# A change to a kernel

A Trainium2 kernel in Tile. Each change is traced through the code before it is run; then its result is given, and at the end why.

## The inputs

From the reference program:

~~~python
D_MODEL = 1024
BATCH = 1
SEQ = 256
DEPTH = 2
GRID_W = 64
CTX_LEN = 256
EPS = 1e-6
F32 = jnp.float32
A_HEADS = 8
A_KV_HEADS = 2
A_GROUP = A_HEADS // A_KV_HEADS
A_HEAD_DIM = 64
A_WINDOW = 128
A_BLOCK = 128
A_SCALE = A_HEAD_DIM ** -0.5
A_Q_W = A_HEADS * A_HEAD_DIM
A_KV_W = A_KV_HEADS * A_HEAD_DIM
ROPE_THETA = 10000.0
ROPE_AXIS_DIM = A_HEAD_DIM // 2
B_HEADS = 4
B_HEAD_DIM = 128
B_W = B_HEADS * B_HEAD_DIM
B_CONV = 5
B_CHUNK = 64
C_HEADS = 4
C_HEAD_DIM = 128
C_W = C_HEADS * C_HEAD_DIM
C_CHUNK = 64
N_BRANCH = 3
BRANCH_WIDTHS = (A_Q_W, B_W, C_W)
MIX_W = A_Q_W + B_W + C_W
D_FF = 2816
N_MOD = 9
IN_WIDTHS = (A_Q_W, A_KV_W, A_KV_W,
             3 * B_W, B_W, 2 * B_HEADS, 2 * B_HEADS,
             C_W, 2 * C_W, C_W, C_W,
             N_BRANCH * D_MODEL)
IN_W = sum(IN_WIDTHS)
kernel_name = "hybrid_gqa_deltanet_hgrn2_dit_block"
_drawn_inputs = setup_inputs
def setup_inputs(seed: int = 0) -> dict:
    key = jax.random.key(seed)
    ks = jax.random.split(key, 20)
    D = D_MODEL
    nrm = lambda k, shape, s: jax.random.normal(k, shape, F32) * s
    dt = jnp.exp(jax.random.uniform(ks[16], (DEPTH, 2, B_HEADS), F32, math.log(1e-3), math.log(1e-1)))
    return {
        "x": nrm(ks[0], (BATCH, SEQ, D), 1.0),
        "c": nrm(ks[1], (BATCH, D), 1.0),
        "ctx": nrm(ks[2], (BATCH, CTX_LEN, D), 1.0),
        "c_ctx": nrm(ks[3], (D,), 1.0),
        "w_ada": nrm(ks[4], (DEPTH, D, N_MOD * D), 0.5 * D ** -0.5),
        "b_ada": nrm(ks[5], (DEPTH, N_MOD * D), 0.02),
        "norm_g": 1.0 + nrm(ks[6], (DEPTH, 3, D), 0.02),
        "w_ffn_gu": nrm(ks[7], (DEPTH, 2, D, 2 * D_FF), D ** -0.5),
        "w_ffn_d": nrm(ks[8], (DEPTH, 2, D_FF, D), D_FF ** -0.5),
        "w_in": nrm(ks[9], (DEPTH, D, IN_W), D ** -0.5),
        "w_branch": nrm(ks[10], (DEPTH, MIX_W, D), A_Q_W ** -0.5),
        "w_out": nrm(ks[11], (DEPTH, D, D), D ** -0.5),
        "a_qk_norm": 1.0 + nrm(ks[12], (DEPTH, 2, A_HEAD_DIM), 0.02),
        "a_sink": nrm(ks[13], (DEPTH, A_HEADS), 0.5),
        "b_conv": nrm(ks[14], (DEPTH, B_CONV, 3 * B_W), B_CONV ** -0.5),
        "b_a_log": jnp.log(jax.random.uniform(ks[15], (DEPTH, 2, B_HEADS), F32, 1.0, 16.0)),
        "b_dt_bias": dt + jnp.log(-jnp.expm1(-dt)),
        "b_norm": 1.0 + nrm(ks[17], (DEPTH, B_HEAD_DIM), 0.02),
        "c_lb": nrm(ks[18], (DEPTH, 2, C_W), 0.1),
        "c_norm": 1.0 + nrm(ks[19], (DEPTH, C_HEAD_DIM), 0.02),
    }
def setup_inputs(seed=0):
    import zlib
    import numpy as np
    out = dict(_drawn_inputs(seed))
    spreads = {}
    factors = {'norm_g': 6.221,
     'a_qk_norm': 8.0,
     'a_sink': 8.0,
     'b_a_log': 4.001,
     'b_norm': 8.0,
     'c_lb': 8.0,
     'c_norm': 8.0}
    for name, (base, spread) in spreads.items():
        noise = np.random.default_rng([zlib.crc32(name.encode()), seed]).standard_normal(out[name].shape)
        drawn = base * np.exp(spread * noise) if base else spread * noise
        out[name] = jnp.asarray(drawn.astype(out[name].dtype))
    for name, factor in factors.items():
        out[name] = (out[name] * factor).astype(out[name].dtype)
    return out
~~~

## The kernel

This version passes the check below. Parts that the changes do not touch are left out, as marked.

~~~python
from collections import deque
from contextlib import ExitStack
import concourse.bass as bass
import concourse.tile as tile
from concourse import mybir
from concourse._compat import with_exitstack
F32 = mybir.dt.float32
F32R = mybir.dt.float32r
BF16 = mybir.dt.bfloat16
AF = mybir.ActivationFunctionType
ALU = mybir.AluOpType
AX = mybir.AxisListType
PSUM = bass.MemoryType.PSUM
P = 128
D = 1024
KT = D // P
S = 256
T = 2 * S
DFF = 2816
NG = DFF // P
NMOD = 9
EPS = 1e-6
HB = 4
US_B0, US_C0, US_A0 = 1.5, 0.5, 1.5
US_B1, US_C1, US_A1 = 1.5, 0.5, 1.5
PS = (4, 4)
US_F = 4.0
NEG = -1e30
O_AQ, O_AK, O_AV = 0, 512, 640
O_B, O_Z, O_BA = 768, 2304, 2816
O_CQ, O_CF, O_CI, O_CO, O_G = 2832, 3344, 4368, 4880, 5392
C_ID, C_GT, C_LE, C_LT, C_GE, C_LV, C_ROPE = 0, 128, 256, 384, 512, 640, 640 + 384
C_NF = C_ROPE + 2 * 64
C_NB = C_NF + 128
C_END = C_NB + 128
# ... lines 36 to 50 left out
        same = (j // (2 * s)) == (i // (2 * s))
# ... lines 52 to 63 left out
def kernel_body(ctx: ExitStack, tc: tile.TileContext, x, c, ctx_in, c_ctx, w_ada, b_ada, norm_g,
# ... lines 65 to 68 left out
    const = ctx.enter_context(tc.tile_pool(name="const", bufs=1))
    hpool = ctx.enter_context(tc.tile_pool(name="hpool", bufs=1))
    wpool = ctx.enter_context(tc.tile_pool(name="wpool", bufs=3))
    spool = ctx.enter_context(tc.tile_pool(name="spool", bufs=2))
    dram = ctx.enter_context(tc.tile_pool(name="dram", bufs=1, space=bass.MemoryType.DRAM))
    pm = ctx.enter_context(tc.tile_pool(name="pm", bufs=PS[0], space=PSUM))
    psmall = ctx.enter_context(tc.tile_pool(name="ps", bufs=PS[1], space=PSUM))
    phase = {}
    uid = [0]
    def nm(s):
        uid[0] += 1
        return f"{s}_{uid[0]}"
    def open_x():
        phase["x"] = ctx.enter_context(ExitStack())
        phase["xp"] = phase["x"].enter_context(tc.tile_pool(name=nm("xp"), bufs=1))
    def xtile(tag, shape=(P, T), bufs=1):
        return phase["xp"].tile(list(shape), F32, tag=tag, name=nm(tag), bufs=bufs)
    def pmm():
        return pm.tile([P, 512], F32, tag="mm", name=nm("mm"))
    def psm():
        return psmall.tile([P, 512], F32, tag="sm", name=nm("sm"))
    def dump(name, ap):
        if name in dbg:
            nc.sync.dma_start(out=dbg[name], in_=ap)
    last_of = {}
    def inorder(key, ins):
        if key in last_of:
            tc.add_manual_dep(ins.ins, last_of[key].name,
                              mybir.DependencyInfo(mybir.DependencyClass.NoSync, mybir.DependencyReason.DATA),
                              reason="slots in program order")
        last_of[key] = ins.ins
        return ins
    mm = nc.tensor.matmul
    act = nc.scalar.activation
    tt = nc.vector.tensor_tensor
    ts = nc.vector.tensor_scalar
    stt = nc.vector.scalar_tensor_tensor
    def bc(ap, axis, shape):
        return ap.unsqueeze(axis).to_broadcast(shape)
    cs = const.tile([P, C_NF], F32, name="cs")
    nc.sync.dma_start(out=cs, in_=cst[:, :C_NF])
    xrow = []
    for src in (ctx_in, x):
        rows = []
        for t in range(2):
            r = wpool.tile([P, D], F32, tag=f"w{'rl'[t]}", name=nm("xr"), padded_shape=[P, 4 * 272])
# ... lines 115 to 117 left out
    ident = cs[:, C_ID:C_ID + P]
# ... lines 119 to 121 left out
    ones = const.tile([P, P], F32, name="ones")
    nc.vector.memset(ones, 1.0)
    identb = const.tile([P, P], BF16, name="identb")
    nc.vector.tensor_copy(out=identb, in_=ident)
    negm = const.tile([P, 2, P], BF16, name="negm")
    cn = spool.tile([P, 2, P], F32, tag="adas", name=nm("cn"), bufs=1)
    nc.sync.dma_start(out=cn, in_=cst[:, C_NF:].rearrange("p (d i) -> p d i", d=2))
    nc.vector.tensor_copy(out=negm, in_=cn)
    lvmi = const.tile([P, 2, 6, 32], mybir.dt.int32, name="lvmi")
    nc.vector.tensor_copy(out=lvmi, in_=lvm)
    def transpose_to(ps, src, k=P):
        nc.tensor.transpose(ps, src, ident[:k, :k])
    vrow = const.tile([84, P], F32, name="vrow")
# ... lines 135 to 140 left out
    vec = const.tile([P, 84], F32, name="vec")
    ps = psm()
    transpose_to(ps[:, :84], vrow, 84)
    nc.vector.tensor_copy(out=vec, in_=ps[:, :84])
    bada, convw = [], []
    for L in range(2):
        r = spool.tile([72, P], F32, tag="vr", name=nm("vr"))
        nc.sync.dma_start(out=r, in_=b_ada[L].rearrange("(k p) -> k p", p=P))
        ps = psm()
        transpose_to(ps[:, :72], r, 72)
        t = const.tile([P, 72], F32, name=nm("bada"))
        nc.vector.tensor_copy(out=t, in_=ps[:, :72])
        bada.append(t)
        r = spool.tile([60, P], F32, tag="vr", name=nm("vr"))
        nc.sync.dma_start(out=r, in_=b_conv[L].rearrange("t (k p) -> (t k) p", p=P))
        ps = psm()
        transpose_to(ps[:, :60], r, 60)
        t = const.tile([P, 60], F32, name=nm("convw"))
        nc.vector.tensor_copy(out=t, in_=ps[:, :60])
        convw.append(t)
    normg = vec[:, 16:64].rearrange("p (l j k) -> p l j k", l=2, j=3)
    csil = const.tile([P, KT, 2], F32, name="csil")
    act(csil[:, :, 0], vec[:, 8:16], AF.Silu)
    act(csil[:, :, 1], vec[:, 0:8], AF.Silu)
    csp = const.tile([P, KT, 32], F32, name="csp")
# ... lines 166 to 168 left out
    lbm = const.tile([P, 4, 8], F32, name="lbm")
# ... lines 170 to 174 left out
    nc.vector.reciprocal(out=lbm[:, 3], in_=lbm[:, 3])
    lb = const.tile([P, 2, 8], F32, name="lb")
# ... lines 177 to 179 left out
    for L in range(2):
        t = const.tile([P, 152], F32, name=nm("small"))
# ... lines 182 to 188 left out
    xt = [xtile(f"x{k}") for k in range(KT)]
    for s_, src in ((0, ctx_in), (1, x)):
# ... lines 191 to 202 left out
    def wload(src, kn, tag="wr"):
        n = src.shape[1]
        r = wpool.tile([P, kn, n], F32, tag=tag, name=nm(tag), bufs=2 if tag == "wa" else 3,
                       padded_shape=[P, 4, 256 if tag == "wa" else 272])
        inorder(tag, nc.sync.dma_start(out=r, in_=src.rearrange("(k p) n -> p k n", p=P)))
        return r
    def wsplit(src, kn):
        return wparts(wload(src, kn), kn, src.shape[1])
    def wparts(r, kn, n):
        hi = wpool.tile([P, kn, n], F32R, tag="wh", name=nm("wh"), padded_shape=[P, 4, 272])
        inorder("wh", nc.scalar.copy(out=hi, in_=r))
        lo = wpool.tile([P, kn, n], F32R, tag="wl", name=nm("wl"), padded_shape=[P, 4, 272])
        inorder("wl", tt(lo, r, hi.bitcast(F32), ALU.subtract))
        return hi, lo
    def wload_parts(src):
        kt = src.shape[0] // P
        for k0 in range(0, kt, 4):
            kn = min(4, kt - k0)
            hi, lo = wsplit(src[k0 * P:(k0 + kn) * P, :], kn)
            yield [(hi[:, k], lo[:, k]) for k in range(kn)]
    def wblock(src):
        return sum(wload_parts(src), [])
    def mm3(ps, w, a, first, last):
        i = mm(ps, w[0], a[0], start=first, stop=False)
        if first:
            inorder("mm", i)
        mm(ps, w[0], a[1], start=False, stop=False)
        mm(ps, w[1], a[0], start=False, stop=last)
    mods = [const.tile([P, 72, 2], F32, name=f"mod{L}") for L in range(2)]
    modA = [const.tile([P, 3, KT, 2], F32, name=f"modA{L}") for L in range(2)]
    modG = [const.tile([P, 3, KT, 2], F32, name=f"modG{L}") for L in range(2)]
    def ada(L, m0, m1, tags=("wa",)):
        n_w = 0
        for m in range(m0, m1):
            for q in range(2):
                ps = psm()
                for hh in range(2):
                    n0 = m * D + q * 512 + hh * 256
                    w = []
                    for k0 in (0, 4):
                        w.append(wload(w_ada[L, k0 * P:(k0 + 4) * P, n0:n0 + 256], 4, tags[n_w % len(tags)]))
                        n_w += 1
                    for k in range(KT):
                        g = k % 4
                        mm(ps[32 * g:32 * g + 32, hh * 256:(hh + 1) * 256], csp[:, k], w[k // 4][:, g],
                           start=(k < 4), stop=(k >= 4))
                    if hh == 0:
                        yield 1.1
                sb = spool.tile([P, 512], F32, tag="adas", name=nm("adas"), bufs=1)
                nc.scalar.copy(out=sb, in_=ps)
                pt = psm()
                for k in range(4):
                    transpose_to(pt[:, k * P:(k + 1) * P], sb[:, k * P:(k + 1) * P])
                av = spool.tile([P, 4, 2], F32, tag="adav", name=nm("adav"))
                nc.vector.tensor_reduce(out=av, in_=pt.rearrange("p (k g s) -> p k s g", k=4, g=4)[:, :, 0:2],
                                        axis=AX.X, op=ALU.add)
                c_ = m * KT + 4 * q
                tt(mods[L][:, c_:c_ + 4], av, bc(bada[L][:, c_:c_ + 4], 2, [P, 4, 2]), ALU.add)
                if q == 0:
                    yield 1.7
            mv = mods[L][:, m * KT:(m + 1) * KT]
            j, kind = divmod(m, 3)
            if kind == 1:
                stt(modA[L][:, j], mv, 1.0, bc(normg[:, L, j], 2, [P, KT, 2]), ALU.add, ALU.mult)
            if kind == 2:
                ts(modG[L][:, j], mv, 0.5 if j != 1 else 1.0, None, ALU.mult)
            yield 1.7
    fillers = deque()
    credit = [0.0]
    class Work:
        def __init__(self, gen):
            self.gen, self.done, self.holds = gen, False, False
        def step(self):
            try:
                cost = next(self.gen)
                self.holds = cost < 0
                return abs(cost)
            except StopIteration:
                self.done, self.holds = True, False
                return 0.0
        def finish(self):
            while not self.done:
                self.step()
    def fill(us):
        credit[0] = min(credit[0] + us, 8.0)
        while fillers and credit[0] > 0:
            credit[0] -= fillers[0].step()
            if fillers[0].done:
                fillers.popleft()
    def settle():
        for w in list(fillers):
            while w.holds:
                w.step()
    def need(works):
        settle()
        for w in works:
            w.finish()
            if w in fillers:
                fillers.remove(w)
    def drive(makers, us):
        active, i = [], 0
        while active or i < len(makers):
            if i < len(makers) and (not active or (len(active) < 2 and active[-1][1])):
                active.append([makers[i](), False])
                i += 1
            for a in list(active):
                try:
                    if next(a[0]) == "mid":
                        a[1] = True
                except StopIteration:
                    active.remove(a)
            fill(us)
    ssq = [None]
    def square(k, c0):
        sq = xtile("sq", bufs=2)
        act(sq[:, c0:], xt[k][:, c0:], AF.Square)
        if k == 0:
            ssq[0] = xtile("ssq")
            nc.vector.tensor_copy(out=ssq[0][:, c0:], in_=sq[:, c0:])
        else:
            tt(ssq[0][:, c0:], ssq[0][:, c0:], sq[:, c0:], ALU.add)
    def norm(L, j, c0):
        nt = (T - c0) // P
        ps = psm()
        for t in range(nt):
            mm(ps[:, t:t + 1], ssq[0][:, c0 + t * P:c0 + (t + 1) * P], ones[:, :1], start=True, stop=True)
        v = spool.tile([P, 4], F32, tag="nv", name=nm("nv"))
        ts(v[:, :nt], ps[:, :nt], 1.0 / D, EPS, ALU.mult, ALU.add)
        nc.vector.reciprocal(out=v[:, :nt], in_=v[:, :nt])
        act(v[:, :nt], v[:, :nt], AF.Sqrt)
        dg = xtile("dg", (P, 4, P))
        tt(dg[:, :nt], bc(ident, 1, [P, nt, P]), bc(v[:, :nt], 2, [P, nt, P]), ALU.mult)
        rs = psm()
        mm(rs[:, :nt * P], ones, dg[:, :nt].rearrange("p t i -> p (t i)"), start=True, stop=True)
        h = []
        for k in range(KT):
            u = xtile("hu", bufs=2)
            tt(u[:, c0:], xt[k][:, c0:], rs[:, :nt * P], ALU.mult)
            for s_ in range(c0 // S, 2):
                sl = slice(s_ * S, (s_ + 1) * S)
                ts(u[:, sl], u[:, sl], modA[L][:, j, k, s_:s_ + 1], mods[L][:, 3 * j * KT + k, s_:s_ + 1],
                   ALU.mult, ALU.add)
            hk = hpool.tile([P, 2, T], F32R, tag=f"h{k}", name=nm("h"))
            nc.scalar.copy(out=hk[:, 0, c0:], in_=u[:, c0:])
            tt(hk[:, 1, c0:], u[:, c0:], hk[:, 0, c0:].bitcast(F32), ALU.subtract)
            h.append(hk)
        return h
    def xadd(k, ps, G, c0):
        for s_ in range(c0 // S, 2):
            sl = slice(s_ * S, (s_ + 1) * S)
            stt(xt[k][:, sl], ps[:, sl], G[:, k, s_:s_ + 1], xt[k][:, sl], ALU.mult, ALU.add)
    def ffn(L, j, f, c0, sqs, us=0.0, between=None):
        def blocks(n0):
            return [wload_parts(w_ffn_gu[L, f, :, o:o + 256]) for o in (n0, DFF + n0)]
        first = blocks(0)
        early = [next(first[0]), next(first[1]), next(first[0])]
        h = norm(L, j, c0)
        if between:
            need([Work(between)])
        if sqs is None:
            xo = xtile("xo", (P, 2, D))
        with ExitStack() as es:
            gp = es.enter_context(tc.tile_pool(name=nm("gp"), bufs=14))
            t0 = 0
            for nh in (12, 10):
                g = []
                for b in range(nh // 2):
# ... lines 370 to 372 left out
                    else:
                        wg, wu = (sum(b, []) for b in blocks(n0))
                    pg, pu = [pmm(), pmm()], [pmm(), pmm()]
                    order = [(k, w, i, ps) for k in range(KT) for w, pss in ((wg, pg), (wu, pu)) for i, ps in enumerate(pss)]
                    if not (t0 == 0 and b == 0):
                        order = [(k, w, i, pss[i]) for i in range(2) for w, pss in ((wg, pg), (wu, pu)) for k in range(KT)]
                    for k, w, i, ps in order:
                        sl = slice(i * P, (i + 1) * P)
                        mm3(ps[:, c0:], (w[k][0][:, sl], w[k][1][:, sl]), (h[k][:, 0, c0:], h[k][:, 1, c0:]),
                            k == 0, k == KT - 1)
                    for i in range(2):
                        sg = gp.tile([P, T], F32, tag="sg", name=nm("sg"), bufs=2)
                        act(sg[:, c0:], pg[i][:, c0:], AF.Silu)
                        gf = gp.tile([P, T], F32, tag="gf", name=nm("gf"), bufs=2)
                        tt(gf[:, c0:], pu[i][:, c0:], sg[:, c0:], ALU.mult)
                        gk = gp.tile([P, 2, T], F32R, tag="g", name=nm("g"))
# ... lines 389 to 391 left out
                    fill(us)
                last = t0 + nh == NG
                for mb in range(4):
                    wd = wblock(w_ffn_d[L, f, t0 * P:(t0 + nh) * P, mb * 256:(mb + 1) * 256])
                    for i in range(2):
                        ps = pmm()
                        sl = slice(i * P, (i + 1) * P)
                        for k in range(nh):
                            mm3(ps[:, c0:], (wd[k][0][:, sl], wd[k][1][:, sl]), (g[k][:, 0, c0:], g[k][:, 1, c0:]),
                                k == 0, k == nh - 1)
                        m = 2 * mb + i
                        xadd(m, ps, modG[L][:, j], c0)
                        if last and sqs:
                            square(m, c0)
                        if last and sqs is None:
                            ps = psm()
                            for t in range(2):
                                transpose_to(ps[:, t * P:(t + 1) * P], xt[m][:, S + t * P:S + (t + 1) * P])
                            nc.scalar.copy(out=xo[:, :, m * P:(m + 1) * P], in_=ps[:, :2 * P].rearrange("p (t i) -> p t i", t=2))
                    if last and sqs is None:
                        sl = slice(mb * 256, (mb + 1) * 256)
                        nc.sync.dma_start(out=out[0, :, sl].rearrange("(t p) n -> p t n", p=P), in_=xo[:, :, sl])
                t0 += nh
    def mixers(L, last):
        c0 = S if last else 0
# ... lines 417 to 419 left out
        wkv = []
        for k0 in (0, 4):
            r = wpool.tile([P, 4, 272], F32, tag="wr", name=nm("wr"))
            inorder("wr", nc.sync.dma_start(out=r[:, :, 0:256], in_=w_in[L, k0 * P:(k0 + 4) * P, O_AK:O_AK + 256].rearrange("(k p) n -> p k n", p=P)))
            inorder("wr", nc.sync.dma_start(out=r[:, :, 256:272], in_=w_in[L, k0 * P:(k0 + 4) * P, O_BA:O_BA + 16].rearrange("(k p) n -> p k n", p=P)))
            hi, lo = wparts(r, 4, 272)
            wkv += [(hi[:, k], lo[:, k]) for k in range(4)]
        h = norm(L, 1, 0)
        need([Work(ada(L, 5, 6))])
        xd = dram.tile([KT, P, T], F32, name=nm("xd"))
        for k in range(KT):
            nc.sync.dma_start(out=xd[k, :, c0:], in_=xt[k][:, c0:])
        gd = dram.tile([3, 4, P, 2, T], F32, name=nm("gd"))
        phase["x"].close()
        sm = small[L]
        es = ctx.enter_context(ExitStack())
        obp = es.enter_context(tc.tile_pool(name=nm("obp"), bufs=1))
        sub = [None, None]
        def open_pool():
            if sub[1]:
                sub[1].close()
            sub[1] = ctx.enter_context(ExitStack())
            sub[0] = sub[1].enter_context(tc.tile_pool(name=nm("bp"), bufs=2))
        def next_op():
            sub[1].close()
            sub[1] = None
            op.append(es.enter_context(tc.tile_pool(name=nm("op"), bufs=1)))
            open_pool()
        def bt(tag, shape=(P, T), dt=F32, bufs=2, pool=None):
            return (pool or sub[0]).tile(list(shape), dt, tag=tag, name=nm(tag), bufs=bufs)
        op = [es.enter_context(tc.tile_pool(name=nm("op"), bufs=1))]
        open_pool()
        def proj(col, emit, cs_=0):
            w = wblock(w_in[L, :, col:col + 256])
            for i in range(2):
                ps = pmm()
                sl = slice(i * P, (i + 1) * P)
                for k in range(KT):
                    mm3(ps[:, cs_:], (w[k][0][:, sl], w[k][1][:, sl]), (h[k][:, 0, cs_:], h[k][:, 1, cs_:]),
                        k == 0, k == KT - 1)
                emit(i, ps)
                yield (5.2 if cs_ == 0 else 2.6) * (-1 if i == 0 else 1)
        def proj_t(col, emit, tiles):
            w = wblock(w_in[L, :, col:col + 256])
            for t in tiles:
                ps = pmm()
                sl = slice(t * P, (t + 1) * P)
                for k in range(KT):
                    mm3(ps[:, :256], (h[k][:, 0, sl], h[k][:, 1, sl]), w[k], k == 0, k == KT - 1)
                emit(t, ps)
                yield 2.6 if t == tiles[-1] else -2.6
        def gates():
            for bi in (1, 2, 0):
                for q in range(4):
                    def eg(i, ps, bi=bi, q=q):
                        gt = bt("gate", pool=obp)
                        act(gt[:, c0:], ps[:, c0:], AF.Sigmoid)
                        nc.gpsimd.dma_start(out=gd[bi, q, :, i, c0:], in_=gt[:, c0:])
                    yield from proj(O_G + bi * D + q * 256, eg, c0)
        def merge(n, o):
            bi = (1, 2, 0)[n]
            ob = []
            for k in range(4):
                t = hpool.tile([P, 2, T], F32R, tag=f"h{k + 4 * (n % 2)}", name=nm("oh"))
                nc.scalar.copy(out=t[:, 0, c0:], in_=o[k][:, c0:])
                tt(t[:, 1, c0:], o[k][:, c0:], t[:, 0, c0:].bitcast(F32), ALU.subtract)
                ob.append(t)
            for q in range(4):
                gt = bt("gm", (P, 2, T))
                nc.sync.dma_start(out=gt[:, :, c0:], in_=gd[bi, q, :, :, c0:])
                n0 = q * 256
                if bi == 0:
                    r = wpool.tile([P, 4, 256], F32, tag="wr", name=nm("wr"))
                    for v in range(2):
                        nc.sync.dma_start(out=r[64 * v:64 * v + 64],
                                          in_=w_branch[L, v * 256:(v + 1) * 256, n0:n0 + 256].rearrange("(k p) n -> p k n", p=64))
                    hi, lo = wparts(r, 4, 256)
                    w = [(hi[:, k], lo[:, k]) for k in range(4)]
                else:
                    w = wblock(w_branch[L, bi * 512:(bi + 1) * 512, n0:n0 + 256])
                for i in range(2):
                    ps = pmm()
                    sl = slice(i * P, (i + 1) * P)
                    for k in range(4):
                        mm3(ps[:, c0:], (w[k][0][:, sl], w[k][1][:, sl]), (ob[k][:, 0, c0:], ob[k][:, 1, c0:]), k == 0, k == 3)
                    m = macc.get(2 * q + i)
                    if n == 0:
                        macc[2 * q + i] = m = bt(f"m{2 * q + i}", bufs=1)
                        tt(m[:, c0:], ps[:, c0:], gt[:, i, c0:], ALU.mult)
                    else:
                        tt(gt[:, i, c0:], ps[:, c0:], gt[:, i, c0:], ALU.mult)
                        nc.gpsimd.tensor_tensor(out=m[:, c0:], in0=m[:, c0:], in1=gt[:, i, c0:], op=ALU.add)
                    yield (2.6 if c0 == 0 else 1.3) * (-1 if i == 0 else 1)
        def head_out(o, gain, zs, res, scale=None):
            sqt = bt("hsq", (P, P), bufs=1)
            ss = bt("hss", (P, 4))
# ... lines 516 to 531 left out
        kraw = bt("kraw", (P, 4, P), bufs=1, pool=obp)
        av = bt("av", (P, 4, P), bufs=1, pool=obp)
        bav = bt("bav", (P, 4, 16), bufs=1)
        pkv = [pmm(), pmm(), pmm(), pmm() if PS[0] > 3 else psm()]
        for k in range(KT):
            for t in range(4):
                sl = slice(t * P, (t + 1) * P)
                mm3(pkv[t][:, :272], (h[k][:, 0, sl], h[k][:, 1, sl]), wkv[k], k == 0, k == KT - 1)
        for t, ps in enumerate(pkv):
            nc.vector.tensor_copy(out=bav[:, t], in_=ps[:, 256:272])
            nc.scalar.copy(out=kraw[:, t], in_=ps[:, 0:P])
            nc.scalar.copy(out=av[:, t], in_=ps[:, P:2 * P])
        beta = bt("beta", (P, 4, 8), bufs=1)
# ... lines 545 to 554 left out
        ps = psm()
# ... lines 556 to 591 left out
        def delta_head(hd, zs):
# ... lines 593 to 611 left out
            DT = bt("DT", (P, 2, 4, P))
# ... lines 613 to 627 left out
            U = bt("U", (P, 2, 4, P))
# ... lines 629 to 643 left out
            Y = bt("Yc", (P, 2, 4, 32))
            X = bt("Xc", (P, 2, 4, 32))
# ... lines 646 to 650 left out
            for lv in range(2, 6):
# ... lines 652 to 669 left out
                X = Xn
                Y = bt("Yc", (P, 2, 4, 32))
                nc.vector.transpose(out=f8(Y), in_=f8(X))
                yield
            YF = bt("YF", (P, 2, 4, P))
# ... lines 675 to 735 left out
            SI = bt("SI", (P, 2, 4, P), bufs=1)
# ... lines 737 to 769 left out
        def silu_emit(tag, lst):
            def emit(i, ps):
                t = bt(tag, bufs=4)
                act(t[:, c0:], ps[:, c0:], AF.Silu)
                lst.append(t)
            return emit
        o_b, o_c = [], []
        zs_b = []
        def b_proj(hp):
            for n, (col, em) in enumerate(((512, 1), (0, 0), (1024, 2))):
                yield from proj(O_B + col + hp * 256, conv_emit(em, hp))
            yield from proj(O_Z + hp * 256, silu_emit("zs", zs_b), c0)
# ... lines 782 to 786 left out
        def mk_b(hd):
            def make():
                if hd == 2:
                    need([bw])
                return delta_head(hd, zs_b[hd])
            return make
# ... lines 793 to 798 left out
            def ecv(t, ps, q=q):
                nc.scalar.copy(out=cv[:, t, q * 256:(q + 1) * 256], in_=ps[:, :256])
            need([Work(proj_t(O_CI + q * 256, ecv, range(4)))])
        def gla_head(hd, qs, fk, zs):
            KK, QQ, TT = [], [], []
# ... lines 804 to 806 left out
            def slot(d, lv):
                n = order.index((d, lv))
                if n % 4 == 0 and n // 4 == len(bank):
                    bank.append(psm().rearrange("p (l t i) -> p l t i", l=4, t=4))
                return bank[n // 4][:, n % 4]
            cc = bt("cc", (P, 4, 32))
            def take(n0, n1):
                for n in range(n0, n1):
                    d, lv = order[n]
                    if n == 0:
                        tt(cc[:, q0:], slot(0, 0)[:, q0:], bc(lvm[:, 0, 0], 1, [P, nq, 32]), ALU.mult)
                    else:
                        nc.vector.copy_predicated(out=cc[:, q0:], mask=bc(lvmi[:, d, lv], 1, [P, nq, 32]), data=slot(d, lv)[:, q0:])
            r32 = lambda b: slice(32 * b, 32 * b + 32)
            for d in range(2):
                f, K = fk[d]
                Q = bt(f"Q{d}")
# ... lines 824 to 833 left out
            for lv in range(7):
# ... lines 835 to 838 left out
                for d in range(2):
                    K, Q = KK[d], QQ[d]
# ... lines 841 to 867 left out
            TC = [TT[d][1][:, T - 8:T - 4] for d in range(2)]
# ... lines 869 to 874 left out
            SI = bt("cS", (P, 2, 4, P), bufs=1)
# ... lines 876 to 905 left out
            def eq(i, ps):
                t = bt("cq", bufs=4)
                act(t[:, c0:], ps[:, c0:], AF.Silu)
                ts(t[:, c0:], t[:, c0:], float(P) ** -0.5, None, ALU.mult)
                qss.append(t)
            yield from proj(O_CQ + hp * 256, eq, c0)
            for d in range(2):
                def ef(i, ps, d=d):
                    f, K = bt(f"cf{d}", bufs=3), bt(f"ck{d}", bufs=3)
                    act(f, ps, AF.Sigmoid)
                    act(K, ps, AF.Sigmoid, scale=-1.0)
                    if L == 1:
                        n = d * 4 + 2 * hp + i
                        l0, l1 = lb[:, 0, n:n + 1], lb[:, 1, n:n + 1]
                        ts(f, f, l1, l0, ALU.mult, ALU.add)
                        ts(K, K, l1, None, ALU.mult)
                    fks[2 * hp + i][d] = (f, K)
# ... lines 923 to 928 left out
        def mk_c(hd):
            def make():
                if hd == 2:
                    need([cw_])
                return gla_head(hd, qss[hd], fks[hd], zs_c[hd])
            return make
# ... lines 935 to 941 left out
            def eqr(t, ps, q=q):
                nc.scalar.copy(out=qraw[t][:, q * 256:(q + 1) * 256], in_=ps[:, :256])
# ... lines 944 to 952 left out
        def qk_norm(src, nh, q, t, dst):
# ... lines 954 to 969 left out
            C, S_ = rt[:, q, t - 2, 0], rt[:, q, t - 2, 1]
# ... lines 971 to 990 left out
        def prep(t):
            qn = bt("qn", (P, 4, 2, 64), bufs=1)
            qk_norm(qraw[t].rearrange("p (h e) -> p h e", h=8), 8, 0, t, qn.rearrange("p g v e -> p v g e"))
            ps = psm()
            for g in range(4):
                transpose_to(ps[:, g * P:(g + 1) * P], qn[:, g].rearrange("p v e -> p (v e)"))
            z = qz[t % 2]
            for v in range(2):
                r = slice(64 * v, 64 * v + 64)
                (nc.vector.tensor_copy if v else nc.scalar.copy)(out=z[r, v], in_=ps[r].rearrange("p (g i) -> p g i", g=4))
            tq[t] = [z, None]
        def att_heads(t, g):
            if t not in tq:
                prep(t)
            z = tq[t][0]
            nk = 4 if t >= 2 else 2
            mx = bt("amx", (P, 4, 2), bufs=4)
            sp = []
            for v in range(2):
                ps = psm()
                mm(ps[:, :nk * P], z[:, v, g], kTt[:, :nk * P], start=True, stop=(t < 2))
                if t == 2:
                    mm(ps[:, 3 * P:], identb, negm[:, 1], start=False, stop=True)
                if t == 3:
                    mm(ps[:, 2 * P:3 * P], identb, negm[:, 0], start=False, stop=True)
                nc.vector.tensor_reduce(out=mx[:, 0, v:v + 1], in_=ps[:, :nk * P], axis=AX.X, op=ALU.max)
                sp.append(ps)
            stt(mx[:, 1], mx[:, 0], 0.125, sink[:, :, g], ALU.mult, ALU.max)
            ts(mx[:, 0], mx[:, 1], -1.0, None, ALU.mult)
            tt(mx[:, 2], sink[:, :, g], mx[:, 1], ALU.subtract)
            act(mx[:, 2], mx[:, 2], AF.Exp)
            prs = []
            for v in range(2):
                pr = bt("apr", bufs=6)
                act(pr[:, :nk * P], sp[v][:, :nk * P], AF.Exp, bias=mx[:, 0, v:v + 1], scale=0.125, accum_out=mx[:, 3, v:v + 1])
                prs.append(pr)
            tt(mx[:, 2], mx[:, 2], mx[:, 3], ALU.add)
            nc.vector.reciprocal(out=mx[:, 2], in_=mx[:, 2])
            for v in range(2):
                ts(prs[v][:, :nk * P], prs[v][:, :nk * P], mx[:, 2, v:v + 1], None, ALU.mult)
            if g == 3 and t + 1 in tch:
                prep(t + 1)
            yield "mid"
            pts = []
            for v in range(2):
                ps = psm()
                for n in range(nk):
                    transpose_to(ps[:, n * P:(n + 1) * P], prs[v][:, n * P:(n + 1) * P])
                pt = bt("apt", (P, 4, P), bufs=4)
                (nc.vector.tensor_copy if v else nc.scalar.copy)(out=pt[:, :nk].rearrange("p n i -> p (n i)"), in_=ps[:, :nk * P])
                pts.append(pt)
            yield
            if g == 0:
                tq[t][1] = pmm()
            po = tq[t][1]
            for n in range(nk):
                for v in range(2):
                    mm(po[64 * v:64 * v + 64, g * P:(g + 1) * P], av[:, n, v * 64:(v + 1) * 64], pts[v][:, n],
                       start=(n == 0), stop=(n == nk - 1))
            if g == 3:
                nc.scalar.copy(out=o_a[:, :, t * P:(t + 1) * P], in_=po.rearrange("p (g i) -> p g i", g=4))
            yield
        macc = {}
        fillers.append(Work(merge(0, o_b)))
        fillers.append(Work(merge(1, o_c)))
        fillers.append(Work(ada(L, 6, 8)))
        if L == 0:
            fillers.append(Work(ada(1, 0, 2)))
        drive([lambda t=t, g=g: att_heads(t, g) for t in tch for g in range(4)], (US_A0, US_A1)[L])
        oa = [o_a[:, g] for g in range(4)]
        for i in range(4):
            dump(f"oa{L}_{i}", oa[i][:, c0:])
        need(list(fillers))
        need([Work(merge(2, oa))])
        mh = []
        for k in range(KT):
            hk = hpool.tile([P, 2, T], F32R, tag=f"h{k}", name=nm("h"))
            nc.scalar.copy(out=hk[:, 0, c0:], in_=macc[k][:, c0:])
            tt(hk[:, 1, c0:], macc[k][:, c0:], hk[:, 0, c0:].bitcast(F32), ALU.subtract)
            mh.append(hk)
# ... lines 1071 to 1073 left out
        for k in range(KT):
            xt[k] = xtile(f"x{k}")
            nc.sync.dma_start(out=xt[k][:, c0:], in_=xd[k, :, c0:])
        for q in range(4):
            w = wblock(w_out[L, :, q * 256:(q + 1) * 256])
            for i in range(2):
                ps = pmm()
                sl = slice(i * P, (i + 1) * P)
                for k in range(KT):
                    mm3(ps[:, c0:], (w[k][0][:, sl], w[k][1][:, sl]), (mh[k][:, 0, c0:], mh[k][:, 1, c0:]), k == 0, k == KT - 1)
                xadd(2 * q + i, ps, modG[L][:, 1], c0)
                square(2 * q + i, c0)
    def layer(L):
        last = L == 1
        if L == 0:
            for k in range(KT):
                square(k, 0)
            need([Work(ada(0, 0, 2, ("wa", "wa", "wr", "wh", "wl")))])
            fillers.append(Work(ada(0, 2, 5)))
        else:
            fillers.append(Work(ada(1, 3, 5)))
        ffn(L, 0, 0, 0, True, US_F, ada(1, 2, 3) if last else None)
        need(list(fillers))
        if stop == f"ffn{L}":
            return True
        mixers(L, last)
        if stop == f"mix{L}":
            return True
        ffn(L, 2, 1, S if last else 0, None if last else True, 0.0, ada(L, 8, 9))
    for L in range(2):
        for k in range(KT):
            dump(f"x{L}_{k}", xt[k])
        if layer(L):
# ... lines 1107 to 1109 left out
_INS = ['x', 'c', 'ctx', 'c_ctx', 'w_ada', 'b_ada', 'norm_g', 'w_ffn_gu', 'w_ffn_d', 'w_in', 'w_branch', 'w_out',
        'a_qk_norm', 'a_sink', 'b_conv', 'b_a_log', 'b_dt_bias', 'b_norm', 'c_lb', 'c_norm']
_OUTS = [((1, 256, 1024), 'float32')]
def kernel(**inputs):
# ... lines 1114 to 1120 left out
    for name in _INS:
        a = _np.ascontiguousarray(inputs[name])
        arrays[f"in_{name}_dram"] = a
        args.append(nc.dram_tensor(f"in_{name}_dram", a.shape, _mybir.dt.from_np(a.dtype), kind="ExternalInput").ap())
    a = consts()
    arrays["const_dram"] = a
    args.append(nc.dram_tensor("const_dram", a.shape, _mybir.dt.from_np(a.dtype), kind="ExternalInput").ap())
    for i, (shape, dtype) in enumerate(_OUTS):
        dt = _mybir.dt.from_np(_np.dtype(dtype))
        args.append(nc.dram_tensor(f"out_{i}_dram", shape, dt, kind="ExternalOutput").ap())
# ... lines 1131 to 1136 left out
~~~

## The check

Each version is built for the chip and then run in the instruction-level simulator with its race detector on. The run must end, and the outputs must be finite and agree with the reference within bounds. A version can fail by a data race, a semaphore race, a deadlock, NaN or inf, wrong values, a read of memory that it has not written, or a refusal by the build. The simulator fills memory that was never written with NaN and refuses most reads of bytes that still belong to an earlier tile. Tile gives a tile its slot at its first write; tiles of one tag take their slots in the order in which the code first writes them, while other ready work may be reordered; a deadlock over slots is found when the kernel is built. The race detector takes semaphore waits and drains, with what follows from them, as order. Queue order serves between TensorE's matmuls and transposes, except in the row-tile case below; on another engine it does not order a compute instruction's write after an earlier compute instruction's read, whatever the distance. It also counts as data races, when nothing orders them, two engines on one PSUM bank and 32-partition quadrant, reads included; two matmuls from different row tiles of one tiling mode into one bank and quadrant; and two Pool instructions in which different Q7 cores both read or both write the same 16 partitions, the cores being counted from each operand's start partition. A wait on an engine's compute instruction covers its earlier compute instructions. Most reads of SBUF or PSUM bytes last written under another tensor's name are refused, padding included.

## Change 1, to the kernel above

~~~diff
--- before.py
+++ after.py
@@ -231,41 +231,41 @@
     mods = [const.tile([P, 72, 2], F32, name=f"mod{L}") for L in range(2)]
     modA = [const.tile([P, 3, KT, 2], F32, name=f"modA{L}") for L in range(2)]
     modG = [const.tile([P, 3, KT, 2], F32, name=f"modG{L}") for L in range(2)]
-    def ada(L, m0, m1, tags=("wa",)):
+    def mods_of(m0, m1):
+        return [(m, q) for m in range(m0, m1) for q in range(2)]
+    def ada(L, parts, tags=("wa",)):
         n_w = 0
-        for m in range(m0, m1):
-            for q in range(2):
-                ps = psm()
-                for hh in range(2):
-                    n0 = m * D + q * 512 + hh * 256
-                    w = []
-                    for k0 in (0, 4):
-                        w.append(wload(w_ada[L, k0 * P:(k0 + 4) * P, n0:n0 + 256], 4, tags[n_w % len(tags)]))
-                        n_w += 1
-                    for k in range(KT):
-                        g = k % 4
-                        mm(ps[32 * g:32 * g + 32, hh * 256:(hh + 1) * 256], csp[:, k], w[k // 4][:, g],
-                           start=(k < 4), stop=(k >= 4))
-                    if hh == 0:
-                        yield 1.1
-                sb = spool.tile([P, 512], F32, tag="adas", name=nm("adas"), bufs=1)
-                nc.scalar.copy(out=sb, in_=ps)
-                pt = psm()
-                for k in range(4):
-                    transpose_to(pt[:, k * P:(k + 1) * P], sb[:, k * P:(k + 1) * P])
-                av = spool.tile([P, 4, 2], F32, tag="adav", name=nm("adav"))
-                nc.vector.tensor_reduce(out=av, in_=pt.rearrange("p (k g s) -> p k s g", k=4, g=4)[:, :, 0:2],
-                                        axis=AX.X, op=ALU.add)
-                c_ = m * KT + 4 * q
-                tt(mods[L][:, c_:c_ + 4], av, bc(bada[L][:, c_:c_ + 4], 2, [P, 4, 2]), ALU.add)
-                if q == 0:
-                    yield 1.7
-            mv = mods[L][:, m * KT:(m + 1) * KT]
+        for m, q in parts:
+            ps = psm()
+            for hh in range(2):
+                n0 = m * D + q * 512 + hh * 256
+                w = []
+                for k0 in (0, 4):
+                    w.append(wload(w_ada[L, k0 * P:(k0 + 4) * P, n0:n0 + 256], 4, tags[n_w % len(tags)]))
+                    n_w += 1
+                for k in range(KT):
+                    g = k % 4
+                    mm(ps[32 * g:32 * g + 32, hh * 256:(hh + 1) * 256], csp[:, k], w[k // 4][:, g],
+                       start=(k < 4), stop=(k >= 4))
+                if hh == 0:
+                    yield 1.1
+            sb = spool.tile([P, 512], F32, tag="adas", name=nm("adas"), bufs=1)
+            nc.scalar.copy(out=sb, in_=ps)
+            pt = psm()
+            for k in range(4):
+                transpose_to(pt[:, k * P:(k + 1) * P], sb[:, k * P:(k + 1) * P])
+            av = spool.tile([P, 4, 2], F32, tag="adav", name=nm("adav"))
+            nc.vector.tensor_reduce(out=av, in_=pt.rearrange("p (k g s) -> p k s g", k=4, g=4)[:, :, 0:2],
+                                    axis=AX.X, op=ALU.add)
+            c_ = m * KT + 4 * q
+            mv = mods[L][:, c_:c_ + 4]
+            tt(mv, av, bc(bada[L][:, c_:c_ + 4], 2, [P, 4, 2]), ALU.add)
             j, kind = divmod(m, 3)
+            kq = slice(4 * q, 4 * q + 4)
             if kind == 1:
-                stt(modA[L][:, j], mv, 1.0, bc(normg[:, L, j], 2, [P, KT, 2]), ALU.add, ALU.mult)
+                stt(modA[L][:, j, kq], mv, 1.0, bc(normg[:, L, j, kq], 2, [P, 4, 2]), ALU.add, ALU.mult)
             if kind == 2:
-                ts(modG[L][:, j], mv, 0.5 if j != 1 else 1.0, None, ALU.mult)
+                ts(modG[L][:, j, kq], mv, 0.5 if j != 1 else 1.0, None, ALU.mult)
             yield 1.7
     fillers = deque()
     credit = [0.0]
@@ -312,51 +312,68 @@
                 except StopIteration:
                     active.remove(a)
             fill(us)
-    ssq = [None]
-    def square(k, c0):
-        sq = xtile("sq", bufs=2)
-        act(sq[:, c0:], xt[k][:, c0:], AF.Square)
+    H = [hpool.tile([P, 2, T], F32R, name=f"h{k}") for k in range(KT)]
+    ssq = [None, None]
+    def cols(s_):
+        return slice(s_ * S, (s_ + 1) * S)
+    def square(k, s_):
+        sq = xtile("sq", (P, S), bufs=4)
+        act(sq, xt[k][:, cols(s_)], AF.Square)
         if k == 0:
-            ssq[0] = xtile("ssq")
-            nc.vector.tensor_copy(out=ssq[0][:, c0:], in_=sq[:, c0:])
+            ssq[s_] = xtile("ssq", (P, S), bufs=2)
+            nc.vector.tensor_copy(out=ssq[s_], in_=sq)
         else:
-            tt(ssq[0][:, c0:], ssq[0][:, c0:], sq[:, c0:], ALU.add)
-    def norm(L, j, c0):
-        nt = (T - c0) // P
+            tt(ssq[s_], ssq[s_], sq, ALU.add)
+    def rms(s_):
         ps = psm()
-        for t in range(nt):
-            mm(ps[:, t:t + 1], ssq[0][:, c0 + t * P:c0 + (t + 1) * P], ones[:, :1], start=True, stop=True)
-        v = spool.tile([P, 4], F32, tag="nv", name=nm("nv"))
-        ts(v[:, :nt], ps[:, :nt], 1.0 / D, EPS, ALU.mult, ALU.add)
-        nc.vector.reciprocal(out=v[:, :nt], in_=v[:, :nt])
-        act(v[:, :nt], v[:, :nt], AF.Sqrt)
-        dg = xtile("dg", (P, 4, P))
-        tt(dg[:, :nt], bc(ident, 1, [P, nt, P]), bc(v[:, :nt], 2, [P, nt, P]), ALU.mult)
+        for t in range(2):
+            mm(ps[:, t:t + 1], ssq[s_][:, t * P:(t + 1) * P], ones[:, :1], start=True, stop=True)
+        v = spool.tile([P, 2], F32, tag="nv", name=nm("nv"))
+        ts(v, ps[:, :2], 1.0 / D, EPS, ALU.mult, ALU.add)
+        nc.vector.reciprocal(out=v, in_=v)
+        act(v, v, AF.Sqrt)
+        dg = xtile("dg", (P, 2, P), bufs=2)
+        tt(dg, bc(ident, 1, [P, 2, P]), bc(v, 2, [P, 2, P]), ALU.mult)
         rs = psm()
-        mm(rs[:, :nt * P], ones, dg[:, :nt].rearrange("p t i -> p (t i)"), start=True, stop=True)
-        h = []
-        for k in range(KT):
-            u = xtile("hu", bufs=2)
-            tt(u[:, c0:], xt[k][:, c0:], rs[:, :nt * P], ALU.mult)
-            for s_ in range(c0 // S, 2):
-                sl = slice(s_ * S, (s_ + 1) * S)
-                ts(u[:, sl], u[:, sl], modA[L][:, j, k, s_:s_ + 1], mods[L][:, 3 * j * KT + k, s_:s_ + 1],
-                   ALU.mult, ALU.add)
-            hk = hpool.tile([P, 2, T], F32R, tag=f"h{k}", name=nm("h"))
-            nc.scalar.copy(out=hk[:, 0, c0:], in_=u[:, c0:])
-            tt(hk[:, 1, c0:], u[:, c0:], hk[:, 0, c0:].bitcast(F32), ALU.subtract)
-            h.append(hk)
-        return h
-    def xadd(k, ps, G, c0):
-        for s_ in range(c0 // S, 2):
-            sl = slice(s_ * S, (s_ + 1) * S)
-            stt(xt[k][:, sl], ps[:, sl], G[:, k, s_:s_ + 1], xt[k][:, sl], ALU.mult, ALU.add)
-    def ffn(L, j, f, c0, sqs, us=0.0, between=None):
+        mm(rs[:, :S], ones, dg.rearrange("p t i -> p (t i)"), start=True, stop=True)
+        return rs
+    def modulate(L, j, s_, rs, k0=0, k1=KT):
+        sl = cols(s_)
+        for k in range(k0, k1):
+            u = xtile("hu", (P, S), bufs=4)
+            tt(u, xt[k][:, sl], rs[:, :S], ALU.mult)
+            ts(u, u, modA[L][:, j, k, s_:s_ + 1], mods[L][:, 3 * j * KT + k, s_:s_ + 1], ALU.mult, ALU.add)
+            nc.scalar.copy(out=H[k][:, 0, sl], in_=u)
+            tt(H[k][:, 1, sl], u, H[k][:, 0, sl].bitcast(F32), ALU.subtract)
+    def norm(L, j, streams):
+        for s_ in streams:
+            modulate(L, j, s_, rms(s_))
+    def xadd(k, ps, G, s_):
+        sl = cols(s_)
+        stt(xt[k][:, sl], ps[:, sl], G[:, k, s_:s_ + 1], xt[k][:, sl], ALU.mult, ALU.add)
+    def pair(w, a, streams, c0, after, split):
+        pss = [pmm(), pmm()]
+        for sl, ss in ([(cols(s_), (s_,)) for s_ in streams] if split else [(slice(c0, T), streams)]):
+            for i, ps in enumerate(pss):
+                for k in range(len(w)):
+                    mm3(ps[:, sl], (w[k][0][:, i * P:(i + 1) * P], w[k][1][:, i * P:(i + 1) * P]),
+                        (a[k][:, 0, sl], a[k][:, 1, sl]), k == 0, k == len(w) - 1)
+                for s_ in ss:
+                    after(i, ps, s_)
+    def ffn(L, j, f, c0, sqs, us=0.0, between=None, start=False):
+        streams = (0, 1) if c0 == 0 else (1,)
         def blocks(n0):
             return [wload_parts(w_ffn_gu[L, f, :, o:o + 256]) for o in (n0, DFF + n0)]
         first = blocks(0)
         early = [next(first[0]), next(first[1]), next(first[0])]
-        h = norm(L, j, c0)
+        if start:
+            rs = [rms(s_) for s_ in streams]
+            for q in range(2):
+                need([Work(ada(0, ((0, q), (1, q)), ("wa", "wa", "wr", "wh", "wl")))])
+                for s_ in streams:
+                    modulate(L, j, s_, rs[s_], 4 * q, 4 * q + 4)
+        else:
+            norm(L, j, streams)
         if between:
             need([Work(between)])
         if sqs is None:
@@ -373,12 +390,16 @@
                     else:
                         wg, wu = (sum(b, []) for b in blocks(n0))
                     pg, pu = [pmm(), pmm()], [pmm(), pmm()]
-                    order = [(k, w, i, ps) for k in range(KT) for w, pss in ((wg, pg), (wu, pu)) for i, ps in enumerate(pss)]
-                    if not (t0 == 0 and b == 0):
-                        order = [(k, w, i, pss[i]) for i in range(2) for w, pss in ((wg, pg), (wu, pu)) for k in range(KT)]
-                    for k, w, i, ps in order:
+                    if n0 == 0:
+                        order = [(k, w, i, ps, cols(s_)) for s_ in streams for k in range(KT)
+                                 for w, pss in ((wg, pg), (wu, pu)) for i, ps in enumerate(pss)]
+                        if start:
+                            order.sort(key=lambda o: o[0] // 4)
+                    else:
+                        order = [(k, w, i, pss[i], slice(c0, T)) for i in range(2) for w, pss in ((wg, pg), (wu, pu)) for k in range(KT)]
+                    for k, w, i, ps, cl in order:
                         sl = slice(i * P, (i + 1) * P)
-                        mm3(ps[:, c0:], (w[k][0][:, sl], w[k][1][:, sl]), (h[k][:, 0, c0:], h[k][:, 1, c0:]),
+                        mm3(ps[:, cl], (w[k][0][:, sl], w[k][1][:, sl]), (H[k][:, 0, cl], H[k][:, 1, cl]),
                             k == 0, k == KT - 1)
                     for i in range(2):
                         sg = gp.tile([P, T], F32, tag="sg", name=nm("sg"), bufs=2)
@@ -393,21 +414,17 @@
                 last = t0 + nh == NG
                 for mb in range(4):
                     wd = wblock(w_ffn_d[L, f, t0 * P:(t0 + nh) * P, mb * 256:(mb + 1) * 256])
-                    for i in range(2):
-                        ps = pmm()
-                        sl = slice(i * P, (i + 1) * P)
-                        for k in range(nh):
-                            mm3(ps[:, c0:], (wd[k][0][:, sl], wd[k][1][:, sl]), (g[k][:, 0, c0:], g[k][:, 1, c0:]),
-                                k == 0, k == nh - 1)
+                    def after(i, ps, s_):
                         m = 2 * mb + i
-                        xadd(m, ps, modG[L][:, j], c0)
+                        xadd(m, ps, modG[L][:, j], s_)
                         if last and sqs:
-                            square(m, c0)
+                            square(m, s_)
                         if last and sqs is None:
                             ps = psm()
                             for t in range(2):
                                 transpose_to(ps[:, t * P:(t + 1) * P], xt[m][:, S + t * P:S + (t + 1) * P])
                             nc.scalar.copy(out=xo[:, :, m * P:(m + 1) * P], in_=ps[:, :2 * P].rearrange("p (t i) -> p t i", t=2))
+                    pair(wd, g, streams, c0, after, last and mb == 3)
                     if last and sqs is None:
                         sl = slice(mb * 256, (mb + 1) * 256)
                         nc.sync.dma_start(out=out[0, :, sl].rearrange("(t p) n -> p t n", p=P), in_=xo[:, :, sl])
@@ -424,8 +441,8 @@
             inorder("wr", nc.sync.dma_start(out=r[:, :, 256:272], in_=w_in[L, k0 * P:(k0 + 4) * P, O_BA:O_BA + 16].rearrange("(k p) n -> p k n", p=P)))
             hi, lo = wparts(r, 4, 272)
             wkv += [(hi[:, k], lo[:, k]) for k in range(4)]
-        h = norm(L, 1, 0)
-        need([Work(ada(L, 5, 6))])
+        norm(L, 1, (0, 1))
+        h = H
         xd = dram.tile([KT, P, T], F32, name=nm("xd"))
         for k in range(KT):
             nc.sync.dma_start(out=xd[k, :, c0:], in_=xt[k][:, c0:])
@@ -480,7 +497,7 @@
             bi = (1, 2, 0)[n]
             ob = []
             for k in range(4):
-                t = hpool.tile([P, 2, T], F32R, tag=f"h{k + 4 * (n % 2)}", name=nm("oh"))
+                t = H[k + 4 * (n % 2)]
                 nc.scalar.copy(out=t[:, 0, c0:], in_=o[k][:, c0:])
                 tt(t[:, 1, c0:], o[k][:, c0:], t[:, 0, c0:].bitcast(F32), ALU.subtract)
                 ob.append(t)
@@ -533,10 +550,11 @@
         av = bt("av", (P, 4, P), bufs=1, pool=obp)
         bav = bt("bav", (P, 4, 16), bufs=1)
         pkv = [pmm(), pmm(), pmm(), pmm() if PS[0] > 3 else psm()]
-        for k in range(KT):
-            for t in range(4):
-                sl = slice(t * P, (t + 1) * P)
-                mm3(pkv[t][:, :272], (h[k][:, 0, sl], h[k][:, 1, sl]), wkv[k], k == 0, k == KT - 1)
+        for s_ in range(2):
+            for k in range(KT):
+                for t in (2 * s_, 2 * s_ + 1):
+                    sl = slice(t * P, (t + 1) * P)
+                    mm3(pkv[t][:, :272], (h[k][:, 0, sl], h[k][:, 1, sl]), wkv[k], k == 0, k == KT - 1)
         for t, ps in enumerate(pkv):
             nc.vector.tensor_copy(out=bav[:, t], in_=ps[:, 256:272])
             nc.scalar.copy(out=kraw[:, t], in_=ps[:, 0:P])
@@ -1053,21 +1071,18 @@
         macc = {}
         fillers.append(Work(merge(0, o_b)))
         fillers.append(Work(merge(1, o_c)))
-        fillers.append(Work(ada(L, 6, 8)))
+        fillers.append(Work(ada(L, mods_of(6, 8 if last else 9))))
         if L == 0:
-            fillers.append(Work(ada(1, 0, 2)))
+            fillers.append(Work(ada(1, mods_of(0, 2))))
         drive([lambda t=t, g=g: att_heads(t, g) for t in tch for g in range(4)], (US_A0, US_A1)[L])
         oa = [o_a[:, g] for g in range(4)]
         for i in range(4):
             dump(f"oa{L}_{i}", oa[i][:, c0:])
         need(list(fillers))
         need([Work(merge(2, oa))])
-        mh = []
         for k in range(KT):
-            hk = hpool.tile([P, 2, T], F32R, tag=f"h{k}", name=nm("h"))
-            nc.scalar.copy(out=hk[:, 0, c0:], in_=macc[k][:, c0:])
-            tt(hk[:, 1, c0:], macc[k][:, c0:], hk[:, 0, c0:].bitcast(F32), ALU.subtract)
-            mh.append(hk)
+            nc.scalar.copy(out=H[k][:, 0, c0:], in_=macc[k][:, c0:])
+            tt(H[k][:, 1, c0:], macc[k][:, c0:], H[k][:, 0, c0:].bitcast(F32), ALU.subtract)
         sub[1].close()
         es.close()
         open_x()
@@ -1076,30 +1091,30 @@
             nc.sync.dma_start(out=xt[k][:, c0:], in_=xd[k, :, c0:])
         for q in range(4):
             w = wblock(w_out[L, :, q * 256:(q + 1) * 256])
-            for i in range(2):
-                ps = pmm()
-                sl = slice(i * P, (i + 1) * P)
-                for k in range(KT):
-                    mm3(ps[:, c0:], (w[k][0][:, sl], w[k][1][:, sl]), (mh[k][:, 0, c0:], mh[k][:, 1, c0:]), k == 0, k == KT - 1)
-                xadd(2 * q + i, ps, modG[L][:, 1], c0)
-                square(2 * q + i, c0)
+            def after(i, ps, s_):
+                xadd(2 * q + i, ps, modG[L][:, 1], s_)
+                square(2 * q + i, s_)
+            pair(w, H, (0, 1) if c0 == 0 else (1,), c0, after, q == 3)
     def layer(L):
         last = L == 1
         if L == 0:
-            for k in range(KT):
-                square(k, 0)
-            need([Work(ada(0, 0, 2, ("wa", "wa", "wr", "wh", "wl")))])
-            fillers.append(Work(ada(0, 2, 5)))
+            for s_ in range(2):
+                for k in range(KT):
+                    square(k, s_)
+            fillers.append(Work(ada(0, mods_of(2, 6))))
         else:
-            fillers.append(Work(ada(1, 3, 5)))
-        ffn(L, 0, 0, 0, True, US_F, ada(1, 2, 3) if last else None)
+            fillers.append(Work(ada(1, mods_of(2, 6))))
+        ffn(L, 0, 0, 0, True, US_F, None, L == 0)
         need(list(fillers))
         if stop == f"ffn{L}":
             return True
         mixers(L, last)
         if stop == f"mix{L}":
             return True
-        ffn(L, 2, 1, S if last else 0, None if last else True, 0.0, ada(L, 8, 9))
+        if last:
+            ffn(L, 2, 1, S, None, 0.0, ada(1, mods_of(8, 9)))
+        else:
+            ffn(L, 2, 1, 0, True)
     for L in range(2):
         for k in range(KT):
             dump(f"x{L}_{k}", xt[k])
~~~

### Trace

1. Hunks in diff order.
 - `ada` takes a list `parts` of (m, q); `mods`, `modA` and `modG` are now written four columns at a time. Banks come from tag "sm" and weights from `tags`.
 - New: `H` (eight persistent hpool tiles), `cols`, per-stream `square` and `rms`, `modulate`, `norm`, per-stream `xadd`, and `pair`. The sq, ssq, dg and hu tags become half as wide with twice the bufs.
 - `ffn` gains `start`. When set, `early` is followed by rms, then two rounds of ada plus modulate.
 - The first gate/up block is ordered by stream, and sorted by `k // 4` when `start` is set.
 - The down projection goes through `pair`.
 - `mixers`: `h = H`, and `need(ada(L, 5, 6))` is removed. `merge` writes H directly, the pkv loop runs stream by stream, the fillers change, and `mh` becomes H.
 - `layer`: the leading `need(ada(0, 0, 2, ...))` is removed, m=5 moves into the fillers, and `ffn(0, ...)` is called with `start` True.

2. Indices in `ada`. For (m, q) = (1, 1): `c_` = 12, `mv` is [P, 4, 2] over columns 12..15, j = 0, kind = 1, `kq` = 4:8. `modA[:, 0, 4:8]` and `normg[:, L, 0, 4:8]` expand to [P, 4, 2]. With m=1, q=0 the slice is 0:4, so both halves together cover the eight columns. Shapes agree.

3. Sizes of the x-pool tags. Per partition: sq was 2 × 2048 and is 4 × 1024; ssq was 2048 and is 2 × 1024; dg was 2048 and is 2 × 1024; hu was 4096 and is 4 × 1024. No growth. H replaces eight tiles of the same shape and bufs=1, named per k in the manner of `mod{L}`.

4. Who writes H before it is read? With c0=0, `modulate` writes both slots over both streams for k 0..7. In the second ffn of layer 1 only stream 1 is normalised, and its matmuls read `slice(256, 512)`. `merge` and the macc copy write `c0:` and are read at `c0:`. A `proj` reading `h` after merge overwrote H would be a concern, but the merge fillers are appended after the branch projections in printed order. Part of that stretch is left out.

5. m=2 for layer 0: is modG written before `xadd` traces its read? Each ada part costs 1.1 + 1.7 = 2.8, and `fill(4.0)` runs six times before the first down block, giving 24 of credit. The two m=2 parts need 5.6. Closed. m=3..5 finish by `need(list(fillers))`, ahead of `mixers`. m=8 of layer 0 is finished by `need(list(fillers))` after attention.

6. PSUM "sm" slots in the start path. `rs = [rms(s_) for s_ in streams]` keeps two banks; the two small `ps` banks are free once `ts` has read them. Each ada part takes `ps` and then `pt`, so 2 + 2 = 4, equal to PS[1]. The next part's `ps` waits for the transpose source copy of the earlier one, which does not depend on the rs readers. No cycle there.

7. SBUF slots in the start path. Does the early prefetch collide with ada's borrowed tags? `early = [next(first[0]), next(first[1]), next(first[0])]` runs before ada. Each `next` calls `wsplit`, which makes one "wr", one "wh" and one "wl" tile. `wpool` has bufs=3, so three early `hi` tiles take all three wh slots and three `lo` tiles take all three wl slots. The wr tiles free themselves once the copy and subtract have read them.

8. Then `ada(0, ((0, 0), (1, 0)), ("wa", "wa", "wr", "wh", "wl"))` is traced. For part (0, 0), hh=0 loads with n_w = 0, 1: wa, wa. hh=1 loads with n_w = 2, 3: wr, wh. Part (1, 0) starts at n_w = 4: wl, then wa, wa, wr. So n_w = 3 asks for a fourth wh tile, and n_w = 4 for a fourth wl tile.

9. Could the fourth wh tile go ahead of an early one? Tiles of a tag are first written in code order, and `inorder(tag, nc.sync.dma_start(...))` also chains it behind the previous wh writer, an early `hi`. So it needs an early `hi` to be released.

10. When is an early `hi` released? After its last reader. The lines that put `early` into `wg` and `wu` (370 to 372) are left out; the prefetched pairs of block 0 have the form that `w[k][0]` and `w[k][1]` take in that block's `mm3`, and no printed line reads them elsewhere. Those matmuls read `H[k][:, 0, cl]`, the earliest with k=0.

11. H[0] is written by `modulate(L, j, s_, rs[s_], 0, 4)`, which reads `modA[L][:, j, k, ...]` and `mods[L][:, k, ...]`. These come from parts (1, 0) and (0, 0). Part (0, 0) writes mods only from a reduction of `pt`, whose `ps` needs the hh=1 matmuls with k 4..7, and these read the n_w = 3 tile. The chain closes: wh load 4 → early release → block-0 matmul → H → modulate → mods of part (0, 0) → matmul on wh load 4. The wl load of part (1, 0) makes a second such cycle through modA. The old code had ada with these tags finish before `ffn` and its `early`, so it had no such cycle; the removed `need` carried that order. This is a deadlock over slots on every schedule.

12. The sorted first block. `order.sort(key=lambda o: o[0] // 4)` is stable, so each ps bank sees stream 0 k 0..3, stream 1 k 0..3, stream 0 k 4..7, stream 1 k 4..7. `mm3` starts with `k == 0`, so stream 1's first matmul has start=True while stream 0's group is open. The Trainium skill's PSUM page says such a matmul clears the written bits of the whole 2 KiB bank in the quadrants it writes, so a later matmul without the flag overwrites. Stream 0 k=4 `w[0], a[0]` then replaces the k 0..3 sum in columns 0:256. By that page, finite wrong values would follow on the chip if the kernel were built.

13. `pair` with split: stream 0 ends with `stop` and is read by `xadd` before stream 1's start clears bits in that bank. Clearing leaves data intact, and per the Tile rules same-bank accesses of PE and DVE are serialised. The unsorted first block in layer 1 and the pkv loop likewise complete one group per bank before opening the next. These close.

14. Weighing. Step 11 is a cycle over slots in the first ffn, found when the kernel is built; step 12 is certain wrong arithmetic but needs a run. The former is met first. The remaining uncertainty is the left-out use of `early`. The forecast is that the build reports a deadlock.

Verdict before the run: it deadlocks (chance of passing: 2 in 100).

### Result

The version deadlocked.

~~~text
DeadlockException: Deadlock detected!
Tile wh_77_360 (needed by I-361, InstDMACopy from kernel.py::207) is waiting for a slot of tag 'wh' of pool 'wpool' (bufs=3); all of that tag's slots are held by wh_57_307, wh_60_313, wh_63_319.
Tile wl_82_381 (needed by I-382, InstDMACopy from kernel.py::207) is waiting for a slot of tag 'wl' of pool 'wpool' (bufs=3); all of that tag's slots are held by wl_58_309, wl_61_315, wl_64_321.
Tile hu_93_436 (needed by I-437, InstTensorTensor from kernel.py::344) is waiting for a slot of tag 'hu' of pool 'xp_21' (bufs=4); all of that tag's slots are held by hu_89_416, hu_90_421, hu_91_426, hu_92_431.
Tile wa_98_457 (needed by I-458, InstDMACopy from kernel.py::207) is waiting for a slot of tag 'wa' of pool 'wpool' (bufs=2); all of that tag's slots are held by wa_83_383, wa_84_393.
Tile wr_122_570 (needed by I-571, InstDMACopy from kernel.py::207) is waiting for a slot of tag 'wr' of pool 'wpool' (bufs=3); all of that tag's slots are held by wr_100_469, wr_109_506, wr_85_395.
If the tiles on a line above must be live at the same time, raise bufs= for their tag or give some of them another tag.
  line 1146, in kernel: with _tile.TileContext(nc) as tc:
~~~

## Trying a fix

Step 11 holds: `wh_77_360` and `wl_82_381` are the borrowed loads; `wh_57_307`, `wh_60_313`, `wh_63_319` and `wl_58_309`, `wl_61_315`, `wl_64_321` are `early`. The `hu`, `wa` and `wr` lines follow from it. Step 12's reopened bank also needs mending.

~~~diff
--- before.py
+++ after.py
@@ -370,5 +370,5 @@
             rs = [rms(s_) for s_ in streams]
             for q in range(2):
-                need([Work(ada(0, ((0, q), (1, q)), ("wa", "wa", "wr", "wh", "wl")))])
+                need([Work(ada(0, ((0, q), (1, q)), ("wa", "wa", "wr")))])
                 for s_ in streams:
                     modulate(L, j, s_, rs[s_], 4 * q, 4 * q + 4)
@@ -392,8 +392,6 @@
                     pg, pu = [pmm(), pmm()], [pmm(), pmm()]
                     if n0 == 0:
-                        order = [(k, w, i, ps, cols(s_)) for s_ in streams for k in range(KT)
-                                 for w, pss in ((wg, pg), (wu, pu)) for i, ps in enumerate(pss)]
-                        if start:
-                            order.sort(key=lambda o: o[0] // 4)
+                        order = [(k, w, i, ps, cl) for cl in ([slice(c0, T)] if start else [cols(s_) for s_ in streams])
+                                 for k in range(KT) for w, pss in ((wg, pg), (wu, pu)) for i, ps in enumerate(pss)]
                     else:
                         order = [(k, w, i, pss[i], slice(c0, T)) for i in range(2) for w, pss in ((wg, pg), (wu, pu)) for k in range(KT)]
~~~

The borrowed loads now use only `wa` and `wr`, whose readers are ada matmuls or the early splits, so the cycle opens. The start block runs full width with k outermost: one group per bank, the halves of `H` still in order. The main risk is the stream-ordered first block elsewhere: four `wh` tiles on three slots, which needs the `pg` matmuls to pass the waiting `pu` ones, as later blocks already do. Left-out lines add some doubt. Chance of passing: 80 in 100.

The patched version passed the check.

The run confirms that the patched version builds and passes (it was not run on a chip); neither hunk was tested alone, so the order hunk is not proven by itself. The patch cures the slot cycle and the reopened bank. It gives up the "wh" and "wl" slots for ada's start loads, and the per-stream order of the start block. The stream-ordered first blocks elsewhere passed as they stand. That `early` feeds block 0 rests on left-out lines.

## Why change 1 failed

One rule decides the deadlock, and a second the fault that no run reached. In Tile, tiles of one tag share its `bufs` slots and are first written in code order, so a load may not borrow a tag whose slots wait on that load's own result. By the Trainium skill's PSUM page, a starting matmul clears the written bits of its whole bank in the quadrants written, so no other group may begin there with such a matmul while one is still accumulating.

In the passing kernel, `need([Work(ada(0, 0, 2, ...))])` ran before `ffn`, so the borrowed tiles came before `early`, and the first block ran each matmul over the full width from `c0`.

The build found the cycle while ordering instructions, so no program exists.

The trace in hindsight. The trace's forecast was right. Steps 7 to 11 decided it. Step 10 rested on the left-out lines that use `early`; the result fits its reading, since those tiles were still held.

The second fault, step 12, rests on the skill page's clearing of a whole bank by a starting matmul. The failing version was never run, so no run showed it. The patched version does not have it: the `order.sort` is gone, and with `start` one `slice(c0, T)`, with c0 = 0, serves each matmul of the first block.

To carry over. When a change moves a prefetch ahead of work that borrows the same pool tags, count the prefetched tiles against `bufs` and check whether their release depends on that borrowing work. When it also reorders matmuls, check that no matmul with `start=True` comes in a bank and quadrant while another group is open there.
